# A change to a kernel

A Trainium2 kernel in raw Bass. Each change is traced through the code before it is run; then its result is given, and at the end why.

## The inputs

From the reference program:

~~~python
D_MODEL = 1024
BATCH = 1
SEQ = 512
DEPTH = 2
DEC_BATCH = 8
DEC_SEQ = 1
PAST_LEN = 1024
PAGE_SIZE = 128
N_MIXERS = 2
N_NSA_LAYERS = (DEPTH + 1) // 2
N_SSM_LAYERS = DEPTH // 2
N_HEADS = 16
HEAD_DIM = 64
N_KV_HEADS = 4
GROUP = N_HEADS // N_KV_HEADS
CMP_BLOCK = 32
CMP_STRIDE = 16
CMP_RATIO = CMP_BLOCK // CMP_STRIDE
SEL_BLOCK = 64
TOP_N = 16
WINDOW = 512
Q_CHUNK = 64
ROPE_THETA = 10000.0
Q_W = N_HEADS * HEAD_DIM
KV_W = N_KV_HEADS * HEAD_DIM
IN_W = Q_W + 6 * KV_W + 3 * N_HEADS
SSM_GROUP = 16
SSM_GROUPS = D_MODEL // SSM_GROUP
SSM_STATE = 64
D_FF = 4 * D_MODEL
EPS = 1e-6
NEG = -1e30
FORCE = 1e9
kernel_name = 'nsa_s5_hybrid_decoder_step'
~~~

The reference program's inputs, by name, type and shape:

~~~text
x_prompt: float32 [1, 512, 1024]
x_sample: float32 [8, 1, 1024]
cache_kv_cmp: float32 [1, 80, 128, 2, 4, 64]
cache_kv_sel: float32 [1, 80, 128, 2, 4, 64]
cache_kv_win: float32 [1, 8, 512, 2, 4, 64]
state_ssm: float32 [1, 8, 2, 64, 64]
page_table: int32 [8, 8]
norm_g: float32 [2, 4, 1024]
mlp_w1: float32 [2, 1024, 4096]
mlp_w2: float32 [2, 4096, 1024]
nsa_w_in: float32 [1, 1024, 2608]
nsa_w_o: float32 [1, 1024, 1024]
nsa_cmp_w1: float32 [1, 2, 2048, 64]
nsa_cmp_w2: float32 [1, 2, 64, 64]
nsa_cmp_pe: float32 [1, 2, 32, 64]
s5_a_re: float32 [1, 64, 64]
s5_a_im: float32 [1, 64, 64]
s5_log_dt: float32 [1, 64]
s5_b_re: float32 [1, 64, 64, 16]
s5_b_im: float32 [1, 64, 64, 16]
s5_c_re: float32 [1, 64, 16, 64]
s5_c_im: float32 [1, 64, 16, 64]
s5_d: float32 [1, 1024]
s5_w_glu: float32 [1, 1024, 1024]
s5_b_glu: float32 [1, 1024]
~~~

## The kernel

This version passes the check below. Parts that the changes do not touch are left out, as marked.

~~~python
from contextlib import ExitStack, contextmanager
import numpy as np
import concourse.bass as bass
from concourse import mybir
F32 = mybir.dt.float32
I32 = mybir.dt.int32
ACT = mybir.ActivationFunctionType
ALU = mybir.AluOpType
AX = mybir.AxisListType
P = 128
D = 1024
SEQ = 512
NB = 8
T = SEQ + NB
HALF = T // 2
KD = D // P
QT = SEQ // P
DFF = 4 * D
KF = DFF // P
NH, HD, NKV, GRP = 16, 64, 4, 4
KVW = NKV * HD
ROW = 2 * KVW
PAST, PAGE = 1024, 128
NPAGE = PAST // PAGE
POOL_PAGES = (5 * NB * NPAGE + 3) // 4
WIN = 512
STRIDE = 16
NSUB = PAST // STRIDE
NCS = NSUB - 1
NSUBP = SEQ // STRIDE
NCP = NSUBP - 1
SELB = 64
NSEL = PAST // SELB + 1
# ... lines 34 to 36 left out
G, CH, NS = 64, 16, 64
GP = G // 2
L = 8
NCH = SEQ // L
# ... lines 41 to 65 left out
    c0, s0 = np.arange(NCS) * STRIDE, np.arange(NSEL) * SELB
# ... lines 67 to 76 left out
    def __init__(self, nc, ctx, dram):
        self.nc, self.ctx, self.dram, self.sems = nc, ctx, dram, []
        self.psum = ctx.enter_context(nc.psum_tensor("psum", [P, 8, 512], F32))
    def buf(self, name, shape, dt=F32, ctx=None):
        return (ctx or self.ctx).enter_context(self.nc.sbuf_tensor(name, shape, dt))
    def sem(self, name):
        self.sems.append(self.nc.alloc_semaphore(name=name))
        return self.sems[-1]
    @contextmanager
    def part(self):
        self.sems = []
        yield
        self.nc.clear_and_free_semaphores(self.sems)
        self.nc.all_engine_barrier()
def rows_of(t):
    return P if t < QT else NB
def stage_inputs(c):
    nc, ps = c.nc, c.psum
    tables, loaded, x_in = c.sem("tables_loaded"), c.sem("const_loaded"), [c.sem(f"x_in{t}") for t in range(QT + 1)]
    turned, kept = c.sem("x_turned"), c.sem("x_kept")
# ... lines 97 to 159 left out
def rms_parts(c, name, src, sq, rs, src_ready=lambda eng: None):
    nc, ps = c.nc, c.psum
    squared, added, summed, rooted, ready = (c.sem(f"{name}_{x}") for x in ("squared", "added", "summed", "rooted", "ready"))
    rs = rs[:]
    def act_part(act):
# ... lines 165 to 172 left out
    def pe_part(pe):
        pe.wait_ge(added, KD - 1)
        for h in range(2):
            mm = nc.tensor.matmul(ps[:, h, 0:HALF], c.ones[:], sq[:, 3, h * HALF:(h + 1) * HALF], start=True, stop=True)
        mm.then_inc(summed, 1)
    def dve_part(dve):
        src_ready(dve)
        for k in range(1, KD):
            dve.wait_ge(squared, k + 1)
            if k >= 2:
                dve.wait_ge(added, k - 1)
            nc.vector.tensor_add(sq[:, 3, :], sq[:, 3, :], sq[:, (k - 1) % 3, :]).then_inc(added, 1)
        dve.wait_ge(summed, 1)
        dve.wait_ge(rooted, 2)
        nc.vector.reciprocal(rs, rs).then_inc(ready, 1)
        dve.wait_ge(ready, 1)
    return act_part, pe_part, dve_part
def norm_parts(c, name, src, dst, layer, which, sq, rs):
    nc = c.nc
    act_part, pe_part, rms_dve = rms_parts(c, name, src, sq, rs)
    done = c.sem(f"{name}_done")
    def dve_part(dve):
        rms_dve(dve)
        for k in range(KD):
            col = (layer * 4 + which) * KD + k
# ... lines 198 to 395 stand in the diff
    nblk = 5
    landed = [c.sem(f"proj_w_landed{s}") for s in range(2)]
    gate_landed, table_landed = c.sem("proj_gate_w_landed"), c.sem("proj_table_landed")
    block_read, filled, freed = c.sem("proj_block_read"), c.sem("proj_bank_filled"), c.sem("proj_bank_freed")
    q_kept, swapped, swap_freed, roped = (c.sem(f"proj_{x}") for x in ("q_kept", "q_swapped", "swap_freed", "q_roped"))
    t1_sem, link, gated, written = c.sem("proj_t1"), c.sem("proj_link"), c.sem("proj_gate_exp"), c.sem("proj_written")
    with ExitStack() as mine:
        w = c.buf("proj_w", [P, 2, KD, NG], ctx=mine)
        wg = c.buf("proj_gate_w", [P, KD, 3 * NH], ctx=mine)
        tmp = c.buf("proj_tmp", [P, T], ctx=mine)
# ... lines 406 to 409 left out
        with nc.Block() as block:
            @block.sync
            def _(sp):
                for b, name in ((swap, "c_swap"), (rope_t, "c_ropeT"), (rope, "c_rope")):
                    sp.dma_start(b[:], c.dram[name]).then_inc(table_landed, 16)
                for j in range(nblk):
                    if j >= 2:
                        sp.wait_ge(block_read, j - 1)
                    sp.dma_start(w[:, j % 2], w_in[:, :, bass.ts(j, NG)]).then_inc(landed[j % 2], 16)
                sp.dma_start(wg[:], w_in[:, :, nblk * NG:]).then_inc(gate_landed, 16)
                compress_first_loads(c, sp)
                names = ("kv_cmp", "kv_sel", "kv_win")
                for b in range(3):
                    for t in range(QT + 1):
                        sp.wait_ge(roped, 8 + b * (QT + 1) + t + 1)
                        if t < QT:
                            dst = c.dram[f"{names[b]}_prompt"][0, 0, t * P:(t + 1) * P].rearrange("t s h d -> t (s h d)")
                        elif b < 2:
                            dst = c.dram[f"{names[b]}_sample"][0, :, 0].rearrange("t s h d -> t (s h d)")
                        else:
                            dst = c.dram["kv_win_sample"][0, :, WIN - 1].rearrange("t s h d -> t (s h d)")
# ... lines 431 to 435 left out
                def start_bank(k):
                    if k == 0 and step >= 6:
                        pe.wait_ge(freed, step - 5)
# ... lines 439 to 580 left out
    nc, ps = c.nc, c.psum
    units, quads = NB // 2 + 1, 4
    steps = 2 * units
    w_ready, landed, pe_turned = c.cmp_w_ready, c.cmp_landed, c.sem("cmp_pe_turned")
    raw, w1, w2, pe_rows = c.cmp_raw, c.cmp_w1, c.cmp_w2, c.cmp_pe_rows
    turned, kept, summed = c.sem("cmp_turned"), [c.sem("cmp_kept_dve"), c.sem("cmp_kept_act")], c.sem("cmp_summed")
    quad_read = c.sem("cmp_quad_read")
    shifted, added, gelued = c.sem("cmp_shifted"), c.sem("cmp_added"), c.sem("cmp_gelued")
# ... lines 589 to 594 left out
        bias = c.buf("cmp_bias", [P, 2], ctx=mine)
        tmp = c.buf("cmp_tmp", [HD, 2, 512], ctx=mine)
# ... lines 597 to 615 left out
            def _(pool):
                queries_pool(pool)
            @block.sync
            def _(sp):
                for g in range(2, NB * NPAGE // 4):
                    if g >= RQ:
                        sp.wait_ge(quad_read, g - RQ + 1)
                    load_quad(c, sp, g)
# ... lines 624 to 773 left out
    nc, ps = c.nc, c.psum
    turned, kept = c.sem("att_k_turned"), c.sem("att_k_kept")
# ... lines 776 to 780 left out
            def _(pe):
                for n in range(4):
                    kind, a = divmod(n, 2)
                    for t in range(QT):
                        mm = nc.tensor.transpose(ps[:, n, t * P:(t + 1) * P], c.kv[:, t, 1 + kind, a * P:(a + 1) * P], c.ident[:])
                    mm.then_inc(turned, 1)
            @block.vector
            def _(dve):
                for n in range(4):
                    kind, a = divmod(n, 2)
                    dve.wait_ge(turned, n + 1)
                    for to in range(2):
                        nc.vector.tensor_copy(kT[to * HD:(to + 1) * HD, kind, 2 * a, :], ps[0:HD, n, :]).then_inc(kept, 1)
            @block.scalar
            def _(act):
                for n in range(4):
                    kind, a = divmod(n, 2)
                    act.wait_ge(kept, 2 * (n + 1))
                    for to in range(2):
                        nc.scalar.copy(kT[to * HD:(to + 1) * HD, kind, 2 * a + 1, :], ps[HD:P, n, :])
        scored, masked, least_d, subbed, exped, scaled = (c.sem(f"attc_{x}") for x in ("scored", "masked", "least", "sub", "exp", "scaled"))
        turned_p, kept_p, summed, rec, gated, pmasked = (c.sem(f"attc_{x}") for x in ("turned", "kept", "summed", "rec", "gated", "pmasked"))
# ... lines 803 to 887 left out
        scored, lowered, exped, recip, scaled, turned_u, kept_u, unit_mul = (
            c.sem(f"att_{x}") for x in ("scored", "lowered", "exped", "recip", "scaled", "turned", "kept", "read"))
# ... lines 890 to 988 left out
    nc, ps = c.nc, c.psum
# ... lines 990 to 997 left out
        for which, src in enumerate((c.qT, c.qrT)):
# ... lines 999 to 1008 left out
        for which in range(2):
# ... lines 1010 to 1013 left out
    def dve_part(dve):
        dve.wait_ge(k_turned, 1)
        nc.vector.tensor_copy(c.knT[:], ps[:, 6, 0:4 * NB].rearrange("p (w a b) -> p w a b", w=2, a=2)).then_inc(k_kept, 1)
    return pool_part, pe_part, dve_part
def stage_sample_attention(c):
    nc, ps = c.nc, c.psum
# ... lines 1020 to 1023 left out
    landed = [[c.sem(f"sa_{kv}_landed{s}") for s in range(RS)] for kv in "kv"]
    written = [c.sem(f"sa_written{s}") for s in range(RS)]
    v_read = c.sem("sa_v_read")
    turned, kept, scored, s_done = c.sem("sa_turned"), c.sem("sa_kept"), c.sem("sa_scored"), c.sem("sa_scores_done")
# ... lines 1028 to 1082 left out
            def _(pool):
                for n in range(NB, 2 * NB):
                    load(pool, n)
# ... lines 1086 to 1097 left out
                def product(n):
                    b, r = divmod(n, 6)
                    part, a = divmod(r, 2)
                    pe.wait_ge(kept, n + 1)
                    nc.tensor.matmul(ps[:, part, :], c.qz[:, 1, a, b, :], kT[:, n % 4, :],
                                     start=(b == 0 and a == 0), stop=(b == NB - 1 and a == 1)).then_inc(scored, 1)
# ... lines 1104 to 1254 left out
        c.oT = c.xT
# ... lines 1256 to 1267 left out
COLS = NCH + 2 * NB
HCOLS = NCH + NB
DVE_GROUPS = 40
C_BANKS = (2, 3, 4, 7)
# ... lines 1272 to 1275 left out
    for _ in range(parts - 1):
# ... lines 1277 to 1281 left out
class Chain:
    def __init__(self, c, eng, name):
        self.eng, self.sem, self.n = eng, c.sem(name), 0
    def __call__(self, ins):
        self.n += 1
        ins.then_inc(self.sem, 1)
        self.eng.wait_ge(self.sem, self.n)
# ... lines 1289 to 1297 left out
def ssm_side(c, keep):
    nc, dram = c.nc, c.dram
# ... lines 1300 to 1303 left out
    c.ut = c.buf("ut", [P, G, COLS], ctx=keep)
    flat = c.ut[:].rearrange("p g x -> p (g x)")
    n_pw, n_bbx = 2 * (L + 1) * A_COLS, G * 2 * CH
    c.pw = flat[:, 0:n_pw].rearrange("p (i e x) -> p i e x", i=2, e=L + 1)
    c.bbx = flat[:, n_pw:n_pw + n_bbx].rearrange("p (g x) -> p g x", g=G)
# ... lines 1309 to 1320 stand in the diff
        def wide(x, n=G):
            return x.unsqueeze(2).to_broadcast([P, n, CH])
        def act_part(act):
            log_dt = dram["s5_log_dt"]
            act.dma_start(dt[:, 0:G], log_dt.to_broadcast([P, G])).then_inc(dt_loaded, 16)
            for i, name in enumerate(("s5_b_re", "s5_b_im")):
                bb = dram[name][0].rearrange("g n c -> n g c")
                act.dma_start(bx[i * NS:(i + 1) * NS], bb).then_inc(b_loaded, 16)
                act.dma_start(by[(1 - i) * NS:(2 - i) * NS], bb).then_inc(b_loaded, 16)
            act.wait_ge(dt_loaded, 16)
            for w in range(2):
                half = slice(w * NS, (w + 1) * NS)
                nc.scalar.activation(dt[half, G:], dt[half, 0:G].rearrange("p (q w) -> p w q", w=2)[:, w], ACT.Exp).then_inc(act_sem, 1)
            act.wait_ge(act_sem, 2)
            nc.scalar.activation(dt[:, 0:G], dt[:, 0:G], ACT.Exp).then_inc(act_sem, 1)
# ... lines 1336 to 1339 left out
        def dve_part(dve):
# ... lines 1341 to 1345 left out
            for shift, out in ((0.0, s2), (0.25, s3)):
# ... lines 1347 to 1349 left out
                src = z[:, 1]
                for part in split(TWO_PI, 3):
                    link(ve.scalar_tensor_tensor(out[:], s1[:], -part, src, ALU.mult, ALU.add))
                    src = out[:]
# ... lines 1354 to 1445 left out
    nc, ps = c.nc, c.psum
    dram = c.dram
# ... lines 1448 to 1453 left out
        def buf(name, shape):
            return c.buf("st_" + name, shape, ctx=mine)
# ... lines 1456 to 1458 left out
        tmp = buf("tmp", [P, G, CH])
        xc = buf("xc", [P, L, KD, COLS])
        kz = buf("kz", [P, G // 4, (2 * L - 1) * CH])
        tmp_p = c.y[:, 5:7].rearrange("p k t -> p (k t)")[:, 0:G * CH].rearrange("p (g c) -> p g c", c=CH)
# ... lines 1463 to 1501 left out
            def _(pool):
                link = Chain(c, pool, "st_pool_link")
                nc.gpsimd.memset(xc[:, :, :, NCH:], 0.0).then_inc(cleared, 1)
                nc.gpsimd.memset(kz[:], 0.0).then_inc(zeroed, 1)
                pool.wait_ge(norm[3], KD)
                pool.wait_ge(c_kept, 4)
                make_m(nc.gpsimd, link, DVE_GROUPS, G, tmp_p)
                pool.sem_inc(m_ready, 1)
# ... lines 1510 to 1558 left out
def stage_ssm(c):
    nc, ps = c.nc, c.psum
    dram = c.dram
# ... lines 1562 to 1565 left out
    with ExitStack() as mine:
        def buf(name, shape, ctx=mine):
            return c.buf("ss_" + name, shape, ctx=ctx)
# ... lines 1569 to 1586 left out
                def _(act):
                    for k in range(KD):
                        for par in range(2):
                            act.wait_ge(xk, k + 1)
                            src = ps[NS:P, k % 3 * 2:k % 3 * 2 + 2, 0:4 * COLS].rearrange("p b (q w x) -> p b q w x", q=2, w=2)
                            for b in range(2):
                                ins = nc.scalar.copy(x[par * NS:(par + 1) * NS, 1, k * 4 + b * 2:k * 4 + b * 2 + 2, :], src[:, b, :, par, :])
                        ins.then_inc(im_kept, 1)
                @block.sync
                def _(sp):
                    sp.dma_start(srow[:], dram["state_ssm"][0].rearrange("b i (q w) n -> q (b i) (w n)", w=2)).then_inc(s_in, 16)
                    for e in range(L):
                        sp.dma_start(ut[e * CH:(e + 1) * CH].rearrange("p (g k) x -> p g (k x)", k=KD),
                                     c.scratch_u.rearrange("(g c) e x -> e c g x", c=CH)[e]).then_inc(back, 16)
# ... lines 1601 to 1630 left out
                def _(dve):
                    carry(dve, nc.vector, Chain(c, dve, "ss_link"), 0, DVE_PAIRS)
                @block.gpsimd
                def _(pool):
                    carry(pool, nc.gpsimd, Chain(c, pool, "ss_pool_link"), DVE_PAIRS, GP)
                @block.sync
                def _(sp):
                    for e in range(L):
                        sp.dma_start(c.wb[e * CH:(e + 1) * CH], c.scratch_k[:, :, e * CH:e * CH + P].rearrange("g c x -> c g x")).then_inc(t_in, 16)
        hx_done, y_done, y_kept, y_sent = c.sem("ss_hx_done"), c.sem("ss_y_done"), c.sem("ss_y_kept"), c.sem("ss_y_sent")
        y_back, skipped, st_done = [c.sem(f"ss_y_back{i}") for i in range(2)], c.sem("ss_skipped"), c.sem("ss_st_done")
        st_kept, st_out, zeroed, hi_done = c.sem("ss_st_kept"), c.sem("ss_st_out"), c.sem("ss_zeroed"), c.sem("ss_hx_im_done")
        with ExitStack() as here:
# ... lines 1644 to 1647 left out
            with nc.Block() as block:
# ... lines 1649 to 1695 left out
                def _(act):
                    for k in range(KD):
                        if k >= 4:
                            act.wait_ge(y_sent, 16 * L * (k // 2 - 1))
                        for h in range(2):
                            act.wait_ge(y_done, 2 * k + h + 1)
                            nc.scalar.copy(yt[:, k // 2 % 2, h * 4:h * 4 + 4, k % 2, :],
                                           ps[:, k % 2 * 2 + h, 0:4 * HCOLS].rearrange("p (g x) -> p g x", g=4)).then_inc(y_kept, 1)
                @block.tensor
                def _(pe):
                    for k in range(KD):
# ... lines 1707 to 1709 left out
                        if k >= 2:
                            pe.wait_ge(y_kept, 2 * (k - 1))
# ... lines 1712 to 1718 left out
                    for n in range(5):
                        if n >= 2:
                            pe.wait_ge(st_kept, n - 1)
                        for j in range(4 if n < 4 else 2):
                            if n < 4:
                                b, i = divmod(n * 4 + j, 2)
                                src = x[:, i, :, NCH + NB + b]
                            else:
# ... lines 1727 to 1763 stand in the diff
    c.scratch_u = nc.dram_tensor("scratch_u", (P, L, KD * COLS), F32, kind="Internal").ap()
    c.scratch_y = nc.dram_tensor("scratch_y", (KD // 2, 8, CH, L, 2 * HCOLS), F32, kind="Internal").ap()
    with ExitStack() as tables:
        c.wb = c.buf("wb", [P, G, P], ctx=tables)
        c.mx = c.buf("mx", [P, G, L + 1, CH], ctx=tables)
        stage_ssm_tables(c, norm_parts(c, "ssm_in", c.hT, c.xT, 1, 0, c.y[:, 0:4], c.y[:, 4]))
        stage_ssm(c)
def program(nc, dram):
    with ExitStack() as ctx:
        c = Core(nc, ctx, dram)
        c.ident = c.buf("ident", [P, P])
# ... lines 1775 to 1782 left out
        c.cols = c.buf("cols", [P, 2 * KD])
        c.g_cols = c.buf("g_cols", [P, 8 * KD])
        c.ones = c.buf("ones", [P, P])
        c.eps = c.buf("eps", [P, 1])
        c.hT = c.buf("hT", [P, KD, T])
        c.xT = c.buf("xT", [P, KD, T])
        c.pages = c.buf("pages", [1, NB * NPAGE], I32)
        with c.part():
            stage_inputs(c)
        with c.part():
            stage_nsa(c)
        keep = ctx.enter_context(ExitStack())
# ... lines 1795 to 1817 stand in the diff
    ("kv_sel_prompt", (1, 1, SEQ, 2, NKV, HD)), ("kv_sel_sample", (1, NB, 1, 2, NKV, HD)),
    ("kv_win_prompt", (1, 1, WIN, 2, NKV, HD)), ("kv_win_sample", (1, NB, WIN, 2, NKV, HD)),
    ("ssm_prompt", (1, 1, 2, G, NS)), ("ssm_sample", (1, NB, 2, G, NS)),
]
def kernel(**inputs):
# ... lines 1823 to 1825 left out
    arrays, dram = {}, {}
    for name, value in [*inputs.items(), *constants().items()]:
        a = np.ascontiguousarray(value)
        arrays[f"in_{name}"] = a
        dram[name] = nc.dram_tensor(f"in_{name}", a.shape, mybir.dt.from_np(a.dtype), kind="ExternalInput").ap()
    for name, shape in OUTPUTS:
        dram[name] = nc.dram_tensor(f"out_{name}", shape, F32, kind="ExternalOutput").ap()
# ... lines 1833 to 1835 left out
~~~

## The check

Each version is built for the chip and then run in the instruction-level simulator with its race detector on. The run must end, and the outputs must be finite and agree with the reference within bounds. A version can fail by a data race, a semaphore race, a deadlock, NaN or inf, wrong values, a read of memory that it has not written, or a refusal by the build. The simulator fills memory that was never written with NaN and refuses most reads of bytes that still belong to an earlier tile. The race detector takes semaphore waits and drains, with what follows from them, as order. Queue order serves between TensorE's matmuls and transposes, except in the row-tile case below; on another engine it does not order a compute instruction's write after an earlier compute instruction's read, whatever the distance. It also counts as data races, when nothing orders them, two engines on one PSUM bank and 32-partition quadrant, reads included; two matmuls from different row tiles of one tiling mode into one bank and quadrant; and two Pool instructions in which different Q7 cores both read or both write the same 16 partitions, the cores being counted from each operand's start partition. A wait on an engine's compute instruction covers its earlier compute instructions. Most reads of SBUF or PSUM bytes last written under another tensor's name are refused, padding included.

## Change 1, to the kernel above

~~~diff
--- before.py
+++ after.py
@@ -198,198 +198,332 @@
             nc.vector.scalar_tensor_tensor(dst[:, k, :], src[:, k, :], c.g_cols[:, col:col + 1], rs[:],
                                            ALU.mult, ALU.mult).then_inc(done, 1)
     return act_part, pe_part, dve_part, done
-def residual_parts(c, name, y, layer, which, sq, rs, src_ready):
-    nc = c.nc
-    act_part, pe_part, rms_dve = rms_parts(c, name, y, sq, rs, src_ready)
-    scaled, done, done_dve = c.sem(f"{name}_scaled"), c.sem(f"{name}_done_pool"), c.sem(f"{name}_done_dve")
-    def dve_part(dve):
-        rms_dve(dve)
-        for k in range(KD):
-            col = (layer * 4 + which) * KD + k
-            nc.vector.scalar_tensor_tensor(y[:, k, :], y[:, k, :], c.g_cols[:, col:col + 1], rs[:],
-                                           ALU.mult, ALU.mult).then_inc(scaled, 1)
-            if k % 2 == 1 and k > 1:
-                dve.wait_ge(scaled, k)
-                nc.vector.tensor_add(c.hT[:, k - 1, :], c.hT[:, k - 1, :], y[:, k - 1, :]).then_inc(done_dve, 1)
-        dve.wait_ge(scaled, KD)
-        nc.vector.tensor_add(c.hT[:, KD - 1, :], c.hT[:, KD - 1, :], y[:, KD - 1, :]).then_inc(done_dve, 1)
-    def pool_part(pool):
-        for k in (0, 1, 3, 5):
-            pool.wait_ge(scaled, k + 1)
-            nc.gpsimd.tensor_add(c.hT[:, k, :], c.hT[:, k, :], y[:, k, :]).then_inc(done, 1)
-    return act_part, pe_part, dve_part, pool_part
 CK = 8
 NG = 512
-class Linear:
-    def __init__(self, c, name, weights, kt, groups, per):
-        self.c, self.name, self.weights, self.kt, self.groups, self.per = c, name, weights, kt, groups, per
-        self.nchunk = kt // CK
-        self.loads, self.ahead = groups * self.nchunk, 0
-        self.landed = [c.sem(f"{name}_w_landed{s}") for s in range(2)]
-        self.read, self.filled = c.sem(f"{name}_w_read"), c.sem(f"{name}_bank_filled")
-        self.freed = [c.sem(f"{name}_even_bank_freed"), c.sem(f"{name}_odd_bank_freed")]
-        assert per * self.nchunk % 2 == 0 and groups % per == 0
-    def load(self, sp, j):
-        self.c.nc.sync.dma_start(self.c.w[:, j % 2], self.weights(j // self.nchunk, j % self.nchunk)).then_inc(self.landed[j % 2], 16)
-    def wait_read(self, sp, j):
-        g, chunk = divmod(j, self.nchunk)
-        if chunk == self.nchunk - 1:
-            sp.wait_ge(self.filled, 8 * (g + 1))
-        else:
-            sp.wait_ge(self.read, g * (self.nchunk - 1) + chunk + 1)
-    def evacuated(self, eng):
-        for sem in self.last:
-            eng.wait_ge(sem, 4 + 8 * self.groups // len(self.last))
-    def run(self, x, evac, before=None, after=None, then=None, side=None):
-        c, nc, ps = self.c, self.c.nc, self.c.psum
-        name, kt, nchunk, per, filled, freed = self.name, self.kt, self.nchunk, self.per, self.filled, self.freed
-        w, body = c.w, per * nchunk
-        with ExitStack() as mine:
-            act_evac, dve_evac, self.last = evac(c, name, filled, freed, per, self.groups // per, mine)
-            with nc.Block() as block:
-                @block.sync
-                def _(sp):
-                    for j in range(self.ahead, self.loads):
-                        if j >= 2:
-                            self.wait_read(sp, j - 2)
-                        self.load(sp, j)
-                    if then is not None:
-                        for j in range(2):
-                            self.wait_read(sp, self.loads - 2 + j)
-                            then.load(sp, j)
-                        then.ahead = 2
-                @block.tensor
-                def _(pe):
-                    if before is not None:
-                        before[1](pe)
-                    pe.sem_inc(freed[0], 4)
-                    pe.sem_inc(freed[1], 4)
-                    with pe.Fori(0, self.groups // per) as it:
-                        for j in range(body):
-                            s, chunk = j % 2, j % nchunk
-                            pe.wait_ge(self.landed[s], it * (16 * body // 2) + 16 * (j // 2 + 1))
-                            for k in range(CK):
-                                kk = chunk * CK + k
-                                if before is not None and j == 0:
-                                    pe.wait_ge(before[3], kk + 1)
-                                for m in range(NG // P):
-                                    for h in range(2):
-                                        bank = m * 2 + h
-                                        if kk == 0:
-                                            pe.wait_ge(freed[h], it * (4 * per) + (j // nchunk) * 4 + m + 1)
-                                        mm = nc.tensor.matmul(ps[:, bank, 0:HALF], w[:, s, k, m * P:(m + 1) * P],
-                                                              x[:, kk, h * HALF:(h + 1) * HALF],
-                                                              start=(kk == 0), stop=(kk == kt - 1))
-                                        if kk == kt - 1:
-                                            mm.then_inc(filled, 1)
-                            if chunk < nchunk - 1:
-                                mm.then_inc(self.read, 1)
-                    if after is not None:
-                        after[1](pe)
-                @block.scalar
-                def _(act):
-                    if before is not None:
-                        before[0](act)
-                    if side is not None:
-                        side[0](act)
-                    act_evac(act)
-                    if after is not None:
-                        after[0](act)
-                @block.vector
-                def _(dve):
-                    if before is not None:
-                        before[2](dve)
-                    if side is not None:
-                        side[1](dve)
-                    dve_evac(dve)
-                    if after is not None:
-                        after[2](dve)
-                if after is not None:
-                    @block.gpsimd
-                    def _(pool):
-                        if side is not None:
-                            side[2](pool)
-                        after[3](pool)
-def evac_copy(dst):
-    def make(c, name, filled, freed, per, iters, mine):
-        nc, ps = c.nc, c.psum
-        def program(eng, copy, h):
-            with eng.Fori(0, iters) as it:
-                for m in range(4 * per):
-                    bank = (m % 4) * 2 + h
-                    eng.wait_ge(filled, it * (8 * per) + 2 * m + h + 1)
-                    copy(dst[:, bass.ds(it * (4 * per) + m, 1), h * HALF:(h + 1) * HALF],
-                         ps[:, bank:bank + 1, 0:HALF]).then_inc(freed[h], 1)
-        return (lambda act: program(act, nc.scalar.copy, 0)), (lambda dve: program(dve, nc.vector.tensor_copy, 1)), freed
-    return make
-def evac_sq_relu(dst):
-    def make(c, name, filled, freed, per, iters, mine):
-        nc, ps = c.nc, c.psum
-        squared = c.sem(f"{name}_squared")
-        tmp = c.buf(f"{name}_relu", [P, 4, HALF], ctx=mine)
-        def act_prog(act):
-            act.sem_inc(squared, 4)
-            with act.Fori(0, iters) as it:
-                for b in range(8 * per):
-                    act.wait_ge(filled, it * (8 * per) + b + 1)
-                    act.wait_ge(squared, it * (8 * per) + b + 1)
-                    nc.scalar.activation(tmp[:, b % 4, :], ps[:, b % 8, 0:HALF], ACT.Relu).then_inc(freed[b % 2], 1)
-        def dve_prog(dve):
-            with dve.Fori(0, iters) as it:
-                for b in range(8 * per):
-                    m, h = b // 2, b % 2
-                    dve.wait_ge(freed[h], it * (4 * per) + m + 5)
-                    nc.vector.tensor_mul(dst[:, bass.ds(it * (4 * per) + m, 1), h * HALF:(h + 1) * HALF],
-                                         tmp[:, b % 4:b % 4 + 1, :], tmp[:, b % 4:b % 4 + 1, :]).then_inc(squared, 1)
-        return act_prog, dve_prog, [squared]
-    return make
-def stage_outputs(c):
+MF = D // P
+def columns(w):
+    view = w.rearrange("(k p) n -> p k n", p=P)
+    return lambda g, chunk: view[:, chunk * CK:(chunk + 1) * CK, g * NG:(g + 1) * NG]
+def stage_mix_mlp(c, layer, w_mix, x, y, bias=None, side=None, outputs=False):
     nc, ps = c.nc, c.psum
-    turned, kept, out = c.sem("y_turned"), c.sem("y_kept"), c.sem("y_written")
+    glu = bias is not None
+    A_FILLS, U_FILLS, D_FILLS = 2 * MF, 2 * KF, 2 * MF
+    U0, D0 = A_FILLS, A_FILLS + U_FILLS
+    GROUPS_U = DFF // NG
+    NCHUNK = KF // CK
+    CHUNKS = 2 + GROUPS_U + 2 * NCHUNK
+    mix_w, up_w, down_w = columns(w_mix), columns(c.dram["mlp_w1"][layer]), columns(c.dram["mlp_w2"][layer])
+    name = f"l{layer}"
+    w_landed = [c.sem(f"{name}_w_landed{s}") for s in range(2)]
+    filled, down_read = c.sem(f"{name}_bank_filled"), c.sem(f"{name}_down_w_read")
+    gelued, mix_kept, gated = c.sem(f"{name}_gelued"), c.sem(f"{name}_mix_kept"), c.sem(f"{name}_gated")
+    relued, hid_done, down_kept = c.sem(f"{name}_relued"), c.sem(f"{name}_hidden_done"), c.sem(f"{name}_down_kept")
+    squared, added, summed, rooted, recip, scaled, joined = (
+        {r: c.sem(f"{name}_{r}_{s}") for r in ("mix", "down")}
+        for s in ("squared", "added", "summed", "rooted", "recip", "scaled", "joined"))
+    x_ready, h_squared, h_added, h_summed, h_rooted, h_recip = (
+        c.sem(f"{name}_{s}") for s in ("x_ready", "h_squared", "h_added", "h_summed", "h_rooted", "h_recip"))
+    y_turned, y_kept, y_written = c.sem(f"{name}_y_turned"), [c.sem(f"{name}_y_kept_{e}") for e in ("act", "dve")], c.sem(f"{name}_y_written")
+    def cols(h):
+        return slice(h * HALF, (h + 1) * HALF)
+    def gain(which, k):
+        at = (layer * 4 + which) * KD + k
+        return c.g_cols[:, at:at + 1]
     with ExitStack() as mine:
-        yr = c.buf("y_rows", [P, QT + 1, D], ctx=mine)
+        w = c.buf(f"{name}_w", [P, 2, CK, NG], ctx=mine)
+        hid = c.buf(f"{name}_hidden", [P, KF, T], ctx=mine)
+        tmp = c.buf(f"{name}_tmp", [P, 4, HALF], ctx=mine)
+        sq, hsq = c.buf(f"{name}_sq", [P, 2, HALF], ctx=mine), c.buf(f"{name}_hsq", [P, 2, HALF], ctx=mine)
+        acc, hacc = c.buf(f"{name}_acc", [P, 2, HALF], ctx=mine), c.buf(f"{name}_hacc", [P, 2, HALF], ctx=mine)
+        rs, hrs = c.buf(f"{name}_rs", [P, 2, HALF], ctx=mine), c.buf(f"{name}_hrs", [P, 2, HALF], ctx=mine)
+        yr = hid[:, 0:10].rearrange("p k t -> p (k t)")[:, 0:(QT + 1) * D].rearrange("p (t d) -> p t d", d=D)
+        side_act, side_dve, side_pool = side(mine, x) if side else (None, None, None)
+        y_banks = [(1, 2), (3, 5), (6, 1), (7, 2), (0, 3)]
         with nc.Block() as block:
+            @block.sync
+            def _(sp):
+                for j in range(CHUNKS):
+                    if j >= 2:
+                        p = j - 2
+                        g, chunk = divmod(p - 2 - GROUPS_U, NCHUNK)
+                        if p < 2 + GROUPS_U:
+                            sp.wait_ge(filled, 8 * (p + 1))
+                        elif chunk < NCHUNK - 1:
+                            sp.wait_ge(down_read, g * (NCHUNK - 1) + chunk + 1)
+                        else:
+                            sp.wait_ge(filled, D0 + 8 * (g + 1))
+                    if j < 2:
+                        src = mix_w(j, 0)
+                    elif j < 2 + GROUPS_U:
+                        src = up_w(j - 2, 0)
+                    else:
+                        src = down_w((j - 2 - GROUPS_U) // NCHUNK, (j - 2 - GROUPS_U) % NCHUNK)
+                    sp.dma_start(w[:, j % 2], src).then_inc(w_landed[j % 2], 16)
+                if outputs:
+                    for t in range(QT + 1):
+                        sp.wait_ge(y_kept[0], (2, 4, 8, 6, 9)[t])
+                        if t == 3:
+                            sp.wait_ge(y_kept[1], 1)
+                        dst = c.dram["y_prompt"][0, t * P:(t + 1) * P, :] if t < QT else c.dram["y_sample"][:, 0, :]
+                        sp.dma_start(dst, yr[0:rows_of(t), t, :]).then_inc(y_written, 16)
+                    sp.wait_ge(y_written, 16 * (QT + 1))
             @block.tensor
             def _(pe):
-                for i in range(2 * (QT + 1)):
-                    t, kk = i // 2, i % 2
+                def start_bank(n):
+                    if 8 <= n < U0 + 8:
+                        pe.wait_ge(mix_kept, n - 7)
+                    elif U0 + 8 <= n < D0 + 8:
+                        pe.wait_ge(relued, n - U0 - 7)
+                    elif n >= D0 + 8:
+                        pe.wait_ge(down_kept, n - D0 - 7)
+                    if n == U0 + 5:
+                        pe.wait_ge(h_rooted, 1)
+                    if n == U0 + 8:
+                        pe.wait_ge(h_rooted, 2)
+                def product(n, s, k, src, kk, last):
+                    h, m = n % 8 // 4, n % 4
+                    if kk == 0:
+                        start_bank(n)
+                    mm = nc.tensor.matmul(ps[:, n % 8, 0:HALF], w[:, s, k, m * P:(m + 1) * P], src[:, kk, cols(h)],
+                                          start=(kk == 0), stop=(kk == last))
+                    if kk == last:
+                        mm.then_inc(filled, 1)
+                    return mm
+                def sum_squares(r, h):
+                    pe.wait_ge(added[r], A_FILLS - 4 * (1 - h))
+                    nc.tensor.matmul(ps[:, 4 * h, 0:HALF], c.ones[:], acc[:, h], start=True, stop=True).then_inc(summed[r], 1)
+                def sum_h_squares(h, bank):
+                    pe.wait_ge(h_added, KD * (h + 1))
+                    nc.tensor.matmul(ps[:, bank, 0:HALF], c.ones[:], hacc[:, h], start=True, stop=True).then_inc(h_summed, 1)
+                pe.wait_ge(w_landed[0], 16)
+                for h in range(2):
+                    for k in range(KD):
+                        if glu:
+                            pe.wait_ge(gelued, h * KD + k + 1)
+                        for m in range(4):
+                            product(h * 4 + m, 0, k, x, k, KD - 1)
+                pe.wait_ge(w_landed[1], 16)
+                for h in range(2):
+                    for m in range(4):
+                        for k in range(KD):
+                            product(8 + h * 4 + m, 1, k, x, k, KD - 1)
+                        if h == 1 and m == 0:
+                            sum_squares("mix", 0)
+                for g in range(GROUPS_U):
+                    j = 2 + g
+                    pe.wait_ge(w_landed[j % 2], 16 * (j // 2 + 1))
+                    n0 = U0 + 8 * g
+                    for h in range(2):
+                        if g == 0:
+                            for k in range(KD):
+                                pe.wait_ge(x_ready, h * KD + k + 1)
+                                for m in range(4):
+                                    product(n0 + h * 4 + m, j % 2, k, x, k, KD - 1)
+                                if h == 0 and k == 0:
+                                    sum_squares("mix", 1)
+                                if h == 0 and k == 4:
+                                    sum_h_squares(0, 5)
+                                if h == 1 and k == 4:
+                                    pe.wait_ge(relued, 1)
+                                    sum_h_squares(1, 0)
+                        else:
+                            for m in range(4):
+                                for k in range(KD):
+                                    product(n0 + h * 4 + m, j % 2, k, x, k, KD - 1)
+                for g in range(2):
+                    for chunk in range(NCHUNK):
+                        j = 2 + GROUPS_U + g * NCHUNK + chunk
+                        pe.wait_ge(w_landed[j % 2], 16 * (j // 2 + 1))
+                        if g == 0:
+                            pe.wait_ge(hid_done, 16 * (chunk + 1))
+                        for h in range(2):
+                            for m in range(4):
+                                for k in range(CK):
+                                    mm = product(D0 + 8 * g + h * 4 + m, j % 2, k, hid, chunk * CK + k, KF - 1)
+                                if g == 1 and chunk == NCHUNK - 1 and h == 1 and m == 0:
+                                    sum_squares("down", 0)
+                        if chunk < NCHUNK - 1:
+                            mm.then_inc(down_read, 1)
+                def turn(t, kk, k):
                     n = rows_of(t)
-                    if i >= 4:
-                        pe.wait_ge(kept, i - 3)
-                    for k in range(4):
-                        mm = nc.tensor.transpose(ps[0:n, i % 4, k * P:(k + 1) * P],
-                                                 c.hT[:, kk * 4 + k, t * P:t * P + n], c.ident[:])
-                    mm.then_inc(turned, 1)
+                    return nc.tensor.transpose(ps[0:n, y_banks[t][kk], k * P:(k + 1) * P],
+                                               c.hT[:, kk * 4 + k, t * P:t * P + n], c.ident[:])
+                def turn_first(t):
+                    for kk in range(2):
+                        for k in range(4):
+                            mm = turn(t, kk, k)
+                        mm.then_inc(y_turned, 1)
+                if outputs:
+                    pe.wait_ge(joined["down"], KD)
+                    turn_first(0)
+                sum_squares("down", 1)
+                if outputs:
+                    turn_first(1)
+                    for kk in range(2):
+                        if kk == 1:
+                            pe.wait_ge(y_kept[0], 3)
+                        for k in range(4):
+                            pe.wait_ge(joined["down"], KD + kk * 4 + k + 1)
+                            for t in (2, 3, 4):
+                                mm = turn(t, kk, k)
+                                if k == 3:
+                                    mm.then_inc(y_turned, 1)
+            @block.scalar
+            def _(act):
+                def square(r, n, src):
+                    if n >= 2:
+                        act.wait_ge(added[r], n - 1)
+                    nc.scalar.activation(sq[:, n % 2], src, ACT.Square).then_inc(squared[r], 1)
+                def keep(r, n):
+                    act.wait_ge(filled, (D0 if r == "down" else 0) + n + 1)
+                    g, h, m = n // 8, n % 8 // 4, n % 4
+                    dst, bank = y[:, g * 4 + m, cols(h)], ps[:, n % 8, 0:HALF]
+                    if r == "mix" and glu:
+                        if n >= 4:
+                            act.wait_ge(gated, n - 3)
+                        nc.scalar.activation(tmp[:, n % 4], bank, ACT.Sigmoid, bias=bias[:, g * 4 + m:g * 4 + m + 1]).then_inc(mix_kept, 1)
+                        act.wait_ge(gated, n + 1)
+                        square(r, n, dst)
+                    else:
+                        square(r, n, bank)
+                        nc.scalar.copy(dst, bank).then_inc(mix_kept if r == "mix" else down_kept, 1)
+                def root(r, h):
+                    act.wait_ge(summed[r], h + 1)
+                    nc.scalar.activation(rs[:, h], ps[:, 4 * h, 0:HALF], ACT.Sqrt, bias=c.eps[:]).then_inc(rooted[r], 1)
+                def h_root(h, bank):
+                    act.wait_ge(h_summed, h + 1)
+                    nc.scalar.activation(hrs[:, h], ps[:, bank, 0:HALF], ACT.Sqrt, bias=c.eps[:]).then_inc(h_rooted, 1)
+                def feed(h, k0, k1):
+                    for k in range(k0, k1):
+                        act.wait_ge(joined["mix"], h * KD + k + 1)
+                        nc.scalar.mul(x[:, k, cols(h)], c.hT[:, k, cols(h)], gain(2, k)).then_inc(x_ready, 1)
+                        if h * KD + k >= 2:
+                            act.wait_ge(h_added, h * KD + k - 1)
+                        nc.scalar.activation(hsq[:, k % 2], c.hT[:, k, cols(h)], ACT.Square).then_inc(h_squared, 1)
+                if glu:
+                    for h in range(2):
+                        for k in range(KD):
+                            nc.scalar.activation(x[:, k, cols(h)], x[:, k, cols(h)], ACT.Gelu_apprx_tanh).then_inc(gelued, 1)
+                for n in range(13):
+                    keep("mix", n)
+                root("mix", 0)
+                keep("mix", 13)
+                feed(0, 0, 3)
+                keep("mix", 14)
+                feed(0, 3, 5)
+                keep("mix", 15)
+                feed(0, 5, 6)
+                root("mix", 1)
+                feed(0, 6, 8)
+                feed(1, 0, 4)
+                h_root(0, 5)
+                feed(1, 4, 8)
+                for n in range(U_FILLS):
+                    if n == 4:
+                        h_root(1, 0)
+                    act.wait_ge(relued, n + 1)
+                    nc.scalar.activation(hid[:, n // 8 * 4 + n % 4, cols(n % 8 // 4)], tmp[:, n % 4], ACT.Square).then_inc(hid_done, 1)
+                if side:
+                    side_act(act)
+                for n in range(13):
+                    keep("down", n)
+                root("down", 0)
+                for n in range(13, 16):
+                    keep("down", n)
+                if outputs:
+                    for n in range(4):
+                        t, kk = n // 2, n % 2
+                        act.wait_ge(y_turned, n + 1)
+                        nc.scalar.copy(yr[:, t, kk * 512:kk * 512 + 512], ps[:, y_banks[t][kk], :]).then_inc(y_kept[0], 1)
+                        if n == 0:
+                            root("down", 1)
+                    for n in range(6):
+                        t, kk = n % 3 + 2, n // 3
+                        if (t, kk) == (3, 1):
+                            continue
+                        act.wait_ge(y_turned, n + 5)
+                        nc.scalar.copy(yr[0:rows_of(t), t, kk * 512:kk * 512 + 512], ps[0:rows_of(t), y_banks[t][kk], :]).then_inc(y_kept[0], 1)
+                else:
+                    root("down", 1)
             @block.vector
             def _(dve):
-                for i in range(2 * (QT + 1)):
-                    t, kk = i // 2, i % 2
-                    n = rows_of(t)
-                    dve.wait_ge(turned, i + 1)
-                    nc.vector.tensor_copy(yr[0:n, t, kk * 512:kk * 512 + 512], ps[0:n, i % 4, :]).then_inc(kept, 1)
-            @block.sync
-            def _(sp):
-                for t in range(QT + 1):
-                    sp.wait_ge(kept, 2 * t + 2)
-                    dst = c.dram["y_prompt"][0, t * P:(t + 1) * P, :] if t < QT else c.dram["y_sample"][:, 0, :]
-                    sp.dma_start(dst, yr[0:rows_of(t), t, :]).then_inc(out, 16)
-                sp.wait_ge(out, 16 * (QT + 1))
-def columns(w):
-    view = w.rearrange("(k p) n -> p k n", p=P)
-    return lambda g, chunk: view[:, chunk * CK:(chunk + 1) * CK, bass.ts(g, NG)]
-def stage_mix_out(c, lin, x, evac, y, layer, up, before=None):
-    with ExitStack() as mine:
-        sq, rs = c.buf(f"mix_sq{layer}", [P, 4, T], ctx=mine), c.buf(f"mix_rs{layer}", [P, T], ctx=mine)
-        lin.run(x, evac, before=before, after=residual_parts(c, f"mix_out{layer}", y, layer, 1, sq, rs, lin.evacuated), then=up)
-def stage_mlp(c, layer, up, side=None):
-    with ExitStack() as mine:
-        hid = c.buf(f"hidden{layer}", [P, KF, T], ctx=mine)
-        sq, rs = c.buf(f"mlp_sq{layer}", [P, 4, T], ctx=mine), c.buf(f"mlp_rs{layer}", [P, T], ctx=mine)
-        down = Linear(c, f"mlp_down{layer}", columns(c.dram["mlp_w2"][layer]), KF, D // NG, 1)
-        up.run(c.xT, evac_sq_relu(hid), before=norm_parts(c, f"mlp_in{layer}", c.hT, c.xT, layer, 2, sq, rs), then=down)
-        down.run(hid, evac_copy(c.xT), side=side and side(mine), after=residual_parts(c, f"mlp_out{layer}", c.xT, layer, 3, sq, rs, down.evacuated))
-def mlp_up(c, layer):
-    return Linear(c, f"mlp_up{layer}", columns(c.dram["mlp_w1"][layer]), KD, DFF // NG, 2)
+                def add(r, n):
+                    h = n % 8 // 4
+                    if r == "mix" and glu:
+                        dve.wait_ge(mix_kept, n + 1)
+                        tile = n // 8 * 4 + n % 4
+                        nc.vector.tensor_mul(y[:, tile, cols(h)], x[:, tile, cols(h)], tmp[:, n % 4]).then_inc(gated, 1)
+                    dve.wait_ge(squared[r], n + 1)
+                    if n % 4 == 0 and n < 8:
+                        nc.vector.tensor_copy(acc[:, h], sq[:, n % 2]).then_inc(added[r], 1)
+                    else:
+                        dve.wait_ge(added[r], n)
+                        nc.vector.tensor_add(acc[:, h], acc[:, h], sq[:, n % 2]).then_inc(added[r], 1)
+                def inverse(r, h):
+                    dve.wait_ge(rooted[r], h + 1)
+                    nc.vector.reciprocal(rs[:, h], rs[:, h]).then_inc(recip[r], 1)
+                    dve.wait_ge(recip[r], h + 1)
+                def h_inverse(h):
+                    dve.wait_ge(h_rooted, h + 1)
+                    nc.vector.reciprocal(hrs[:, h], hrs[:, h]).then_inc(h_recip, 1)
+                    dve.wait_ge(h_recip, h + 1)
+                def join(r, h, s0, s1):
+                    for s in range(s0, s1):
+                        if s < KD:
+                            nc.vector.scalar_tensor_tensor(y[:, s, cols(h)], y[:, s, cols(h)], gain(1 if r == "mix" else 3, s), rs[:, h],
+                                                           ALU.mult, ALU.mult).then_inc(scaled[r], 1)
+                        if 1 <= s <= KD:
+                            k = s - 1
+                            dve.wait_ge(scaled[r], h * KD + k + 1)
+                            nc.vector.tensor_add(c.hT[:, k, cols(h)], c.hT[:, k, cols(h)], y[:, k, cols(h)]).then_inc(joined[r], 1)
+                        if s >= 3 and r == "mix":
+                            k = s - 3
+                            dve.wait_ge(h_squared, h * KD + k + 1)
+                            if k == 0:
+                                nc.vector.tensor_copy(hacc[:, h], hsq[:, k % 2]).then_inc(h_added, 1)
+                            else:
+                                dve.wait_ge(h_added, h * KD + k)
+                                nc.vector.tensor_add(hacc[:, h], hacc[:, h], hsq[:, k % 2]).then_inc(h_added, 1)
+                for n in range(13):
+                    add("mix", n)
+                inverse("mix", 0)
+                join("mix", 0, 0, 2)
+                add("mix", 13)
+                join("mix", 0, 2, 5)
+                add("mix", 14)
+                join("mix", 0, 5, 7)
+                add("mix", 15)
+                join("mix", 0, 7, KD + 3)
+                inverse("mix", 1)
+                join("mix", 1, 0, KD + 3)
+                for n in range(U_FILLS):
+                    if n % 4 == 0 and n < 8:
+                        h_inverse(n // 4)
+                    h = n % 8 // 4
+                    dve.wait_ge(filled, U0 + n + 1)
+                    if n >= 4:
+                        dve.wait_ge(hid_done, n - 3)
+                    nc.vector.scalar_tensor_tensor(tmp[:, n % 4], ps[:, n % 8, 0:HALF], 0.0, hrs[:, h], ALU.max, ALU.mult).then_inc(relued, 1)
+                if side:
+                    side_dve(dve)
+                for n in range(13):
+                    add("down", n)
+                inverse("down", 0)
+                join("down", 0, 0, 3)
+                add("down", 13)
+                join("down", 0, 3, 6)
+                add("down", 14)
+                join("down", 0, 6, KD + 1)
+                add("down", 15)
+                inverse("down", 1)
+                join("down", 1, 0, KD + 1)
+                if outputs:
+                    dve.wait_ge(y_turned, 9)
+                    nc.vector.tensor_copy(yr[:, 3, 512:1024], ps[:, y_banks[3][1], :]).then_inc(y_kept[1], 1)
+            if side:
+                @block.gpsimd
+                def _(pool):
+                    side_pool(pool)
 def stage_project(c, norm):
     nc, ps = c.nc, c.psum
     w_in = c.dram["nsa_w_in"][0].rearrange("(k p) n -> p k n", p=P)
@@ -1309,12 +1443,13 @@
     c.bby = flat[:, n_pw + n_bbx:n_pw + n_bbx + G * CH].rearrange("p (g x) -> p g x", g=G)
     c.a1p = c.buf("a1p", [P, 3, GP], ctx=keep)
     c.a8p = c.buf("a8p", [P, 3, SUP, GP], ctx=keep)
-    def parts(mine):
+    def parts(mine, spare):
         def buf(name, shape, dt=F32):
             return c.buf("sd_" + name, shape, dt, ctx=mine)
         s1, s2, s3, s4 = (buf(f"s{i}", [P, A_COLS]) for i in range(4))
         ki, z, dt, f = buf("ki", [P, A_COLS], I32), buf("z", [P, 2, A_COLS]), buf("dt", [P, A_COLS]), buf("f", [P, 2, G])
-        bx, by, tmp_p = buf("bx", [P, G, CH]), buf("by", [P, G, CH]), buf("tmp", [P, G, CH])
+        flat_spare = spare[:].rearrange("p k t -> p (k t)")
+        bx, by, tmp_p = (flat_spare[:, i * G * CH:(i + 1) * G * CH].rearrange("p (g c) -> p g c", c=CH) for i in range(3))
         q1, q2 = buf("q1", [P, GP]), buf("q2", [P, GP])
         v = buf("v", [P, 2, 8, L, CH])
         pw, al = c.pw, c.al
@@ -1727,37 +1862,6 @@
                                 src = x[:, j, :, NCH - 1]
                             mm = nc.tensor.transpose(ps[0:GP, 4 + n % 2, j * P:(j + 1) * P], src, c.ident[:])
                         mm.then_inc(st_done, 1)
-def gelu_parts(c, y):
-    nc = c.nc
-    done = c.sem("gelu_done")
-    def act_part(act):
-        for k in range(KD):
-            nc.scalar.activation(y[:, k, :], y[:, k, :], ACT.Gelu_apprx_tanh).then_inc(done, 1)
-    def nothing(eng):
-        pass
-    return act_part, nothing, nothing, done
-def evac_glu(dst, y, bias):
-    def make(c, name, filled, freed, per, iters, mine):
-        nc, ps = c.nc, c.psum
-        gated = c.sem(f"{name}_gated")
-        tmp = c.buf(f"{name}_sig", [P, 4, HALF], ctx=mine)
-        def act_prog(act):
-            act.sem_inc(gated, 4)
-            with act.Fori(0, iters) as it:
-                for b in range(8 * per):
-                    act.wait_ge(filled, it * (8 * per) + b + 1)
-                    act.wait_ge(gated, it * (8 * per) + b + 1)
-                    nc.scalar.activation(tmp[:, b % 4, :], ps[:, b % 8, 0:HALF], ACT.Sigmoid,
-                                         bias=bias[:, bass.ds(it * (4 * per) + b // 2, 1)]).then_inc(freed[b % 2], 1)
-        def dve_prog(dve):
-            with dve.Fori(0, iters) as it:
-                for b in range(8 * per):
-                    m, h = b // 2, b % 2
-                    dve.wait_ge(freed[h], it * (4 * per) + m + 5)
-                    tile, cols = bass.ds(it * (4 * per) + m, 1), slice(h * HALF, (h + 1) * HALF)
-                    nc.vector.tensor_mul(dst[:, tile, cols], y[:, tile, cols], tmp[:, b % 4:b % 4 + 1, :]).then_inc(gated, 1)
-        return act_prog, dve_prog, [gated]
-    return make
 def stage_s5(c):
     nc = c.nc
     c.scratch_k = nc.dram_tensor("scratch_k", (G, CH, (2 * L - 1) * CH), F32, kind="Internal").ap()
@@ -1795,23 +1899,13 @@
         with c.part():
             side = ssm_side(c, keep)
             with ExitStack() as mine:
-                c.w = c.buf("w0", [P, 2, CK, NG], ctx=mine)
-                out = Linear(c, "nsa_o", columns(c.dram["nsa_w_o"][0]), KD, D // NG, 2)
-                up = mlp_up(c, 0)
-                with ExitStack() as here:
-                    y = c.buf("nsa_y", [P, KD, T], ctx=here)
-                    stage_mix_out(c, out, c.oT, evac_copy(y), y, 0, up)
-                stage_mlp(c, 0, up, side)
+                y = c.buf("nsa_y", [P, KD, T], ctx=mine)
+                stage_mix_mlp(c, 0, c.dram["nsa_w_o"][0], c.oT, y, side=side)
         c.y = c.buf("ssm_y", [P, KD, T], ctx=keep)
         with c.part():
             stage_s5(c)
-        with c.part(), ExitStack() as mine:
-            c.w = c.buf("w1", [P, 2, CK, NG], ctx=mine)
-            glu = Linear(c, "glu", columns(c.dram["s5_w_glu"][0]), KD, D // NG, 2)
-            up = mlp_up(c, 1)
-            stage_mix_out(c, glu, c.y, evac_glu(c.xT, c.y, c.cols[:, KD:]), c.xT, 1, up, gelu_parts(c, c.y))
-            stage_mlp(c, 1, up)
-            stage_outputs(c)
+        with c.part():
+            stage_mix_mlp(c, 1, c.dram["s5_w_glu"][0], c.y, c.xT, bias=c.cols[:, KD:], outputs=True)
 OUTPUTS = [
     ("y_prompt", (1, SEQ, D)), ("y_sample", (NB, 1, D)),
     ("kv_cmp_prompt", (1, 1, SEQ, 2, NKV, HD)), ("kv_cmp_sample", (1, NB, 1, 2, NKV, HD)),
~~~

### Trace

1. Hunks in order.
- Hunk 1 removes `residual_parts`, `Linear`, the `evac_*` makers, `stage_outputs` and the mix/MLP stages. It adds `stage_mix_mlp`, with buffers `w`, `hid`, `tmp`, `sq/hsq`, `acc/hacc`, `rs/hrs`, PSUM banks 0-7 and about 35 semaphores. `yr` is a view of `hid`.
- Hunk 2 makes `bx, by, tmp_p` views of `spare`, which is `x`.
- Hunk 3 removes `gelu_parts` and `evac_glu`.
- Hunk 4 calls the new stage twice: layer 0 with x = `c.oT` (= `c.xT`) and y = `nsa_y`, layer 1 with x = `c.y` and y = `c.xT`.

2. Weight slots. CHUNKS = 2+8+8 = 18. Load j=2 waits filled 8, j=3 filled 16, j=11 (p=9) filled 80. Load j=12 (p=10) waits `down_read` 1, j=15 (p=13, g=0, chunk=3) filled 88, and j=17 (p=15, g=1, chunk=1) `down_read` 5. PE adds `down_read` for chunks 0-2 of each g, six in all. Each load follows the reads of load j-2, so one DMA per slot semaphore is in flight.

3. Mix fills, banks n%8. Fill 8 waits mix_kept 1 and fill 15 waits mix_kept 8. In the plain case the increment is on the copy, after the square. In the GLU case it is on the sigmoid, and the later square reads `dst`, not the bank. Both orders free the bank properly.

4. Does `sum_squares("mix", 0)` overwrite a live bank 0? It waits added 12, so squared 12 has passed, and ACT's copy of fill 8 is earlier. `acc[:, 0]` then holds n = 0-3 and 8-11, all of half 0. The mix 1 sum waits added 16 and writes bank 4, whose fill 12 was kept before the square of n=15.

5. Are the roots read before the banks refill? Fill 16 (bank 0) follows x_ready 1, which ACT issues after `root("mix", 0)`. Fill 20 (bank 4) follows x_ready 9, after `root("mix", 1)`. Fill 21 (bank 5) waits h_rooted 1 and fill 24 (bank 0) waits h_rooted 2. `sum_h_squares(1, 0)` waits relued 1, the DVE read of fill 16.

6. Possible cycle among ACT, DVE and PE in the joins.
- DVE s=3 wants h_squared 1. ACT gives it in `feed(0, 0, 3)`, after keep 13, which DVE served with `add("mix", 13)`. ACT's k=2 needs joined 3, made at s=3 before its wait, and h_added 1, made at that same s.
- s=6 wants h_squared 4: `feed(0, 3, 5)` follows keep 14, and DVE has done add 14.
- s=8 wants 6: `feed(0, 5, 6)` needs joined 6 and h_added 4, both from s=6.
- s=9 wants 7, after `root("mix", 1)`. PE sums that after k=0 of fills 16-19, needing only x_ready 1, mix_kept 12 and added 16.
- PE at h=0, k=4 wants h_added 8, reached at s=10. Fill 21 wants h_rooted 1; ACT reaches it after `feed(1, 0, 4)`, which needs only DVE. `relued` 1 comes once join 1 ends, needing x and h work from ACT alone.
- DVE at n=4 wants h_rooted 2: ACT passes n=0-3 first, and PE has summed at k=4. No cycle.

7. Overwriting x. `feed(0, ...)` writes cols(0) after filled 14; fills 8-11 were the last mix readers of cols(0). `feed(1, ...)` follows filled 16. In the GLU case DVE's reads of x in half 0 ended with gated 12, and keep 13 waited gated 14.

8. hsq slots: index i waits h_added i-1, which is the add of i-2, and KD=8 keeps parity. tmp: relu n waits hid_done n-3. The first relus overwrite GLU tmp, whose last DVE read (gated 16) was waited by ACT before squared 16, on which DVE waited. y: copies for tiles follow squares, but joins wait rooted, which follows keep 12 or 15.

9. Arithmetic. x is hT times gain without the rms. `ALU.max, ALU.mult` with hrs restores a positive column factor, and the square follows. This equals the squared relu of the normed product. hid tile n//8*4+n%4, chunk of 8 tiles, hid_done 16 per chunk: they agree.

10. Down phase. Fill 80 waits relued 57; fill 88 waits down_kept 1. `sum_squares("down", 0)` comes within the last chunk after fill 92, in bank 0, waiting added 12. `sum_squares("down", 1)` uses bank 4. ACT and DVE interleave as in step 6 without the h part: DVE `join("down", 0, 6, 9)` ends with joined 8 before add 15, and ACT's keeps do not wait on it.

11. Outputs.
- t=0 uses banks 1 and 2 after joined 8; tokens 0-127 lie in half 0, as do t=1's 128-255. Token block 2 starts at 256 and waits joined 9 upward.
- Bank 7 (t=3) could meet the copy of fill 15, issued after its square. Joined 9 follows `rooted` 2, and that root is after keep 15 on ACT. Safe.
- kk=1 uses banks 1, 2, 3 after y_kept 3, the copies of t=0 and of t=1 kk=0.
- y_turned: 4, then 5-7, then 8-10; ACT waits n+5 and DVE waits 9. y_kept order gives t2=8, t3=6 plus DVE 1, t4=9, as SP waits. `root("down", 1)` comes after y copy 0, which needs only turn_first(0).
- yr takes 5120 of the 5200 columns of `hid[:, 0:10]`; all PE reads of hid precede y_turned.

12. Spare. 3*1024 = 3072 columns fit 4160. ACT's DMAs into `bx`, `by` follow relued 64, thus filled 80, after PE's last x read. DVE's side work follows its own wait on filled 80. Does Pool touch `tmp_p` too early? Its block starts at stage begin, and its first waits are in left-out lines. The products that tmp serves probably need `bx`/`by`, which land late, but that is not printed.

13. Space in layer 0: 32768+66560+4160+12480+16640 = 132608, plus ut 20480, hT/xT 33280, v 8192, small ones around 7 KB, some 202 KB in decimal. The limit is about 212992 bytes by the Trainium skill's SBUF page (usable space on trn2). The left-out buffers prevent a full total. Moving 12288 bytes into x offsets much of the growth.

14. Operands: one PSUM input for the DVE relu and fp32 throughout. `nc.scalar.mul` with a [P,1] gain is a per-partition scale; the ScalarE page allows pointer scales. The removed classes have no printed user left.

15. Weighing. No fault was met in the printed lines. The riskiest access is Pool's `tmp_p` in `c.xT`, closed if Pool first waits for loaded data; for the printed engines `act.wait_ge(relued, n + 1)` closes it. Next come the unprinted space and bank 7 in the output, closed by `pe.wait_ge(joined["down"], KD + kk * 4 + k + 1)`. The forecast is a pass.

Verdict before the run: it passes the check (chance of passing: 77 in 100).

### Result

The version passed the check. It also gave the right result on a Trainium2 chip.

## Why change 1 passed

A near version deadlocked:

~~~text
DeadlockException: Deadlock detected!
simulate(): machine quiescent with 5 timeline(s) still parked — deadlock:
  Core 0: SP is stuck at I-13400 (DMACopy, kernel.py:268): l1_y_kept_act (Sem131) is 9 and must be >= 10. Everything found on this core that adds to it has run; ACT I-15152 (TensorCopy, kernel.py:445) is the last in program order.
  Core 0: PE is stuck at I-15636 (EventSemaphore, just after kernel.py:349): barrier_Pool_Activation_PE_DVE_SP_release (Sem97) is 0 and must be >= 1. PL I-15643 (EventSemaphore, just before kernel.py:89) would add 4, but comes 1 instruction after I-15642, where PL is stuck; 1 more instruction would add to it.
[cut]
~~~

From that version to this one:

~~~diff
--- before.py
+++ after.py
@@ -262,5 +262,5 @@
                 if outputs:
                     for t in range(QT + 1):
-                        sp.wait_ge(y_kept[0], (2, 4, 8, 7, 10)[t])
+                        sp.wait_ge(y_kept[0], (2, 4, 8, 6, 9)[t])
                         if t == 3:
                             sp.wait_ge(y_kept[1], 1)
~~~

The easiest place to break was the hand-counted output tail. In `stage_mix_mlp`, ACT adds one to `y_kept[0]` per copy. The first loop gives 4. The second has six trips but skips `(t, kk) == (3, 1)`, which DVE copies and counts on `y_kept[1]`. ACT's total is therefore 9: t=2 kk=0 makes 5, t=3 kk=0 makes 6, t=4 kk=0 makes 7, t=2 kk=1 makes 8 and t=4 kk=1 makes 9.

The line `sp.wait_ge(y_kept[0], (2, 4, 8, 6, 9)[t])` asks for exactly these values, with `sp.wait_ge(y_kept[1], 1)` completing t=3.

The near version had `(2, 4, 8, 7, 10)`, whose 10 counts the skipped copy. Its message says `l1_y_kept_act` is 9 and must be >= 10, that everything adding to it has run, and that SP is stuck. That is the t=4 wait; PE stands at the closing barrier. Its 7 for t=3 was only one copy later than needed and could be met.

The deciding rule, that a wait above the sum of all increments never ends, follows from the code's counts and the message.

The trace in hindsight. The forecast was right. Step 11 decided it: "t2=8, t3=6 plus DVE 1, t4=9" matches the recount of nine ACT copies, and the near run's 9 agrees. One false phrase is in step 6: join 1 "needing x and h work from ACT alone". At s=7 the half-1 join waits `h_squared` 13, from `feed(1, 4, 8)`, which ACT issues after `h_root(0, 5)`; that needs PE's `h_summed` 1. PE needs only `x_ready` 5 and `h_added` 8 there, both earlier, so no cycle results. Step 12 rested on left-out Pool waits and step 13 on an incomplete space total; the passing result settles both for this version.

To carry over. When a change splits copies between two engines with separate semaphores, number each engine's increments through every skipped trip and compare each consumer's wait, the last above all, with that running count.
